# A change to a kernel

A Trainium2 kernel in Tile. Each change is traced through the code before it is run; then its result is given, and at the end why.

## The inputs

From the reference program:

~~~python
D_MODEL = 1024
BATCH = 1
SEQ = 1024
DEPTH = 2
MEM_LEN = 256
CHUNK = 64
NORM_EPS = 1e-6
GLA_HEADS = 4
GLA_DK = 64
GLA_DV = 96
GLA_RANK = 16
GLA_GATE_NORMALIZER = 16.0
GDN_HEADS = 4
GDN_DK = 96
GDN_DV = 96
GDN_CONV = 5
XA_HEADS = 4
XA_DH = 64
GLA_W = GLA_HEADS * GLA_DV
GDN_W = GDN_HEADS * GDN_DV
XA_W = XA_HEADS * XA_DH
MIX_W = GLA_W + GDN_W + XA_W
GDN_QKV_W = 2 * GDN_HEADS * GDN_DK + GDN_W
IN_SIZES = (
    GLA_HEADS * GLA_DK,
    GLA_HEADS * GLA_DK,
    GLA_W,
    GLA_W,
    2 * GLA_RANK,
    GDN_QKV_W,
    GDN_W,
    2 * GDN_HEADS,
    2 * GDN_HEADS,
    XA_W,
    XA_W,
)
IN_W = sum(IN_SIZES)
kernel_name = "hymba_gla_gdn_memxattn_encoder"
_drawn_inputs = setup_inputs
def setup_inputs(seed: int = 0) -> dict:
    key = jax.random.key(seed)
    ks = jax.random.split(key, 20)
    f32 = jnp.float32
    x = jax.random.normal(ks[0], (BATCH, SEQ, D_MODEL), f32)
    mem = jax.random.normal(ks[1], (BATCH, MEM_LEN, D_MODEL), f32)
    norm_w = 1.0 + 0.02 * jax.random.normal(ks[2], (DEPTH, D_MODEL), f32)
    w_in = jax.random.normal(ks[3], (DEPTH, D_MODEL, IN_W), f32) * D_MODEL ** -0.5
    gla_w2 = jax.random.normal(ks[4], (DEPTH, 2, GLA_RANK, GLA_HEADS * GLA_DK), f32) * GLA_RANK ** -0.5
    gla_b = 0.1 * jax.random.normal(ks[5], (DEPTH, 2, GLA_HEADS * GLA_DK), f32)
    gla_norm_w = 1.0 + 0.02 * jax.random.normal(ks[6], (DEPTH, GLA_DV), f32)
    gdn_conv_w = jax.random.normal(ks[7], (DEPTH, GDN_QKV_W, GDN_CONV), f32) * GDN_CONV ** -0.5
    gdn_a_log = jnp.log(jax.random.uniform(ks[8], (DEPTH, 2, GDN_HEADS), f32, 1.0, 16.0))
    dt = jnp.exp(jax.random.uniform(ks[9], (DEPTH, 2, GDN_HEADS), f32,
                                    math.log(1e-3), math.log(1e-1)))
    gdn_dt_bias = dt + jnp.log(-jnp.expm1(-dt))
    gdn_norm_w = 1.0 + 0.02 * jax.random.normal(ks[10], (DEPTH, GDN_DV), f32)
    mem_norm_w = 1.0 + 0.02 * jax.random.normal(ks[11], (DEPTH, D_MODEL), f32)
    xa_w_kv = jax.random.normal(ks[12], (DEPTH, D_MODEL, 2 * XA_W), f32) * D_MODEL ** -0.5
    xa_norm_w = 1.0 + 0.02 * jax.random.normal(ks[13], (DEPTH, XA_DH), f32)
    w_out = jax.random.normal(ks[14], (DEPTH, MIX_W, D_MODEL), f32) * MIX_W ** -0.5
    final_norm_w = 1.0 + 0.02 * jax.random.normal(ks[15], (D_MODEL,), f32)
    return {"x": x, "mem": mem, "norm_w": norm_w, "w_in": w_in, "gla_w2": gla_w2, "gla_b": gla_b,
            "gla_norm_w": gla_norm_w, "gdn_conv_w": gdn_conv_w, "gdn_a_log": gdn_a_log,
            "gdn_dt_bias": gdn_dt_bias, "gdn_norm_w": gdn_norm_w, "mem_norm_w": mem_norm_w,
            "xa_w_kv": xa_w_kv, "xa_norm_w": xa_norm_w, "w_out": w_out, "final_norm_w": final_norm_w}
def setup_inputs(seed=0):
    import zlib
    import numpy as np
    out = dict(_drawn_inputs(seed))
    spreads = {}
    factors = {'gla_b': 2.705,
     'gla_norm_w': 5.671,
     'gdn_norm_w': 6.135,
     'mem_norm_w': 5.153,
     'xa_norm_w': 7.341,
     'final_norm_w': 2.86}
    for name, (base, spread) in spreads.items():
        noise = np.random.default_rng([zlib.crc32(name.encode()), seed]).standard_normal(out[name].shape)
        drawn = base * np.exp(spread * noise) if base else spread * noise
        out[name] = __import__('jax').numpy.asarray(drawn.astype(out[name].dtype))
    for name, factor in factors.items():
        out[name] = (out[name] * factor).astype(out[name].dtype)
    return out
~~~

## The kernel

This version passes the check below. Parts that the changes do not touch are left out, as marked.

~~~python
import math
import numpy as np
import concourse.bass as bass
import concourse.tile as tile
from concourse import mybir
from concourse.masks import make_identity
F32 = mybir.dt.float32
F32R = mybir.dt.float32r
I32 = mybir.dt.int32
BF16 = mybir.dt.bfloat16
AF = mybir.ActivationFunctionType
ALU = mybir.AluOpType
AX = mybir.AxisListType
MT = bass.MemoryType
P = 128
T = 1024
D = 1024
DEPTH = 2
NT = 8
KT = 8
HEADS = 4
HD = 96
GK = 64
MEM = 256
EPS = 1e-6
IN_W = 3376
C_GQ, C_GK, C_GV, C_GZ, C_LR = 0, 256, 512, 896, 1280
C_QKV, C_DZ, C_DB, C_DA, C_XQ, C_XZ = 1312, 2464, 2848, 2856, 2864, 3120
NEG = -30000.0
FILL = 1900
LAG = 2
PRE_D = 24
INV0 = 20000
INV = 6000
CUT = 30
MIX0 = 4
DEN0 = 3
ORD = (4, 3, 5, 2, 6, 1, 7, 0)
class Kern:
    def __init__(self, tc, a, out):
        self.tc = tc
        self.nc = tc.nc
        self.a = a
        self.out = out
        self.flip = 0
    def pool(self, name, bufs=1, side=None, space=None):
        kw = dict(name=name, bufs=bufs)
        if space is not None:
            kw["space"] = space
        if space is not MT.DRAM:
            kw["reuse_waits"] = "tile"
        if side is not None:
            kw["side"] = side
        cm = self.tc.tile_pool(**kw)
        p = cm.__enter__()
        p_close = lambda: cm.__exit__(None, None, None)
        return p, p_close
    def act(self, out, in_, func=AF.Copy, **kw):
        return self.nc.scalar.activation(out, in_, func, **kw)
    def tt(self, out, a, b, op):
        return self.nc.vector.tensor_tensor(out, a, b, op=op)
    def ptt(self, out, a, b, op):
        return self.nc.gpsimd.tensor_tensor(out, a, b, op=op)
    def pin(self, i):
        self.tc.keep_in_program_order(i)
        return i
    def mat(self, *args, **kw):
        return self.pin(self.nc.tensor.matmul(*args, **kw))
    def tpose(self, *args, **kw):
        return self.pin(self.nc.tensor.transpose(*args, **kw))
    def sigmoid(self, out, x):
        self.act(out, x, AF.Exp, scale=-1.0)
        self.act(out, out, AF.Ln, bias=self.epsb(1.0, out))
        self.act(out, out, AF.Exp, scale=-1.0)
    def evac(self, out, in_):
        self.flip ^= 1
        if self.flip:
            self.act(out, in_)
        else:
            self.nc.vector.tensor_copy(out, in_)
    def rstd(self, out, ss, n, eps=EPS, mul=1.0):
        m2 = 1.0 / (mul * mul)
        self.act(out, ss, AF.Ln, scale=m2 / n, bias=self.epsb(m2 * eps, out))
        self.act(out, out, AF.Exp, scale=-0.5)
    def epsb(self, v, like):
        n = like.shape[0]
        return self.consts[round(v, 12)][0:n, :]
    def setup(self):
        nc = self.nc
        nc.scalar.preload_act_table_set("natural_log_exp_and_others")
        self.C, c0 = self.pool("C", side="left")
        C = self.C
        self.ident = C.tile([P, P], F32, name="ident")
# ... lines 94 to 96 left out
        for v in (EPS, EPS * HD, 1.0):
            key = round(v, 12)
            if key not in self.consts:
                t = C.tile([P, 1], F32, name=f"cst{len(self.consts)}")
                nc.vector.memset(t, v)
                self.consts[key] = t
        self.gB = C.tile([P, P], F32, name="gB")
        self.egc = C.tile([P, NT, 8], F32, name="egc")
        self.ekend = C.tile([P, NT, 8], F32, name="ekend")
        self.dec = C.tile([P, 2, NT, 8], F32, name="dec")
        self.nalog = C.tile([P, 8], F32, name="nalog")
        self.dtb = C.tile([P, 8], F32, name="dtb")
        self.convw = C.tile([P, 9, 5], F32, name="convw")
        self.onw = C.tile([P, KT], F32, name="onw")
        self.M = [C.tile([P, 4, NT, 64], F32, name=f"M{d}") for d in range(2)]
        self.DR, c1 = self.pool("DR", space=MT.DRAM)
        self.PS, c2 = self.pool("PS", space=MT.PSUM)
        self.closers = [c2, c1, c0]
    def psum(self, **bufs):
        p, close = self.pool("PX", space=MT.PSUM)
        self.PX, self.bufs = p, bufs
        return close
    def ps(self, tag, shape):
        tag = self.alias.get(tag, tag)
        if tag == "mm":
            return self.mm(shape)
        return self.PX.tile(shape, F32, tag=tag, name=tag, bufs=self.bufs[tag])
    def mm(self, shape=(P, 512)):
        return self.PS.tile(list(shape), F32, tag="mm", name="mm", bufs=2)
    def tr(self, shape=(P, 4, 128)):
        return self.ps("tr", list(shape))
    def split_w(self, pool, src, shape, tag, bufs):
        hi = pool.tile(shape, F32R, tag=tag + "h", name=tag + "h", bufs=bufs)
        raw = pool.tile(shape, F32, tag=tag + "l", name=tag + "r", bufs=bufs + 1)
        lo = pool.tile(shape, F32R, tag=tag + "l", name=tag + "l", bufs=bufs + 1)
        self.nc.sync.dma_start(raw, src)
        self.act(hi, raw)
        self.ptt(lo, raw, hi.bitcast(F32), ALU.subtract)
        return hi, lo
    def mm3(self, out, ah, al, bh, bl, first, last):
        mm = self.mat
        mm(out, ah, bh, start=first, stop=False)
        mm(out, ah, bl, start=False, stop=False)
        mm(out, al, bh, start=False, stop=last)
    def layer(self, l, xin, xout):
        self.sa, self.sb = ("left", "right") if l % 2 == 0 else ("right", "left")
        self.phase_norm(l, xin)
        self.phase_proj(l)
        self.phase_mix(l, xin, xout)
    def norm_rows(self, x, w_bc, out, junk, ss):
        self.act(junk, x, AF.Square, accum_out=ss)
        self.rstd(ss, ss, x.shape[-1])
        self.nc.vector.scalar_tensor_tensor(out, x, ss[:, 0:1], w_bc, op0=ALU.mult, op1=ALU.mult)
    def phase_norm(self, l, xin):
        nc = self.nc
        a = self.a
        self.Hp, self.closeH = self.pool("H", side=self.sa)
        self.W, self.closeW = self.pool("W", side=self.sa)
        N0, closeN0 = self.pool("N0", side=self.sb)
        self.Hh, self.Hl = [[None, None] for _ in range(4)], [[None, None] for _ in range(4)]
        for h in range(2):
            for k in range(4):
                self.Hh[k][h] = self.Hp.tile([P, 2, 512], F32R, name=f"Hh{k}{h}")
                self.Hl[k][h] = self.Hp.tile([P, 2, 512], F32R, name=f"Hl{k}{h}")
        self.lr_d = self.DR.tile([32, T], F32, tag="lrd", name="lr_d")
        closePX = self.psum(tr=2)
        x0 = N0.tile([P, D], F32, name="x0")
        nw = N0.tile([P, D], F32, name="nw")
        junk = N0.tile([P, D], BF16, name="junk")
        xs = {}
        def load(t):
            xs[t] = x0 if t == ORD[0] else N0.tile([P, D], F32, tag="x", name="x", bufs=3)
            nc.sync.dma_start(xs[t], xin[t])
# ... lines 170 to 174 left out
        for k in range(4):
            hi = N0.tile([P, 2, 432], F32R, name=f"w0h{k}")
            raw = N0.tile([P, 2, 432], F32, tag=f"w0l{k + 1}", name=f"w0r{k}", bufs=1)
            ks = slice(2 * k, 2 * k + 2)
            nc.sync.dma_start(raw[:, :, 48:432], win[:, ks, C_GV:C_GV + 384])
            nc.sync.dma_start(raw[:, :, 0:32], win[:, ks, C_LR:C_LR + 32])
            nc.sync.dma_start(raw[:, :, 32:48], win[:, ks, C_DB:C_DB + 16])
            w0h.append(hi)
            w0r.append(raw)
        self.ba = N0.tile([P, NT, 16], F32, name="ba")
        nc.sync.dma_start(self.convw, a["gdn_conv_w"][l].rearrange("(f p) j -> p f j", p=P))
# ... lines 186 to 190 left out
        self.vg = self.DR.tile([NT, P, 384], F32, tag="vg", name="vg")
        lr_tok = N0.tile([P, NT, 32], F32, name="lr_tok")
        def rows(t):
# ... lines 194 to 196 left out
            ss = N0.tile([P, 1], F32, tag="ss", name="ss", bufs=2)
            self.norm_rows(x, nw, x, junk, ss)
            for g in range(2):
# ... lines 200 to 203 left out
                for j in range(2):
# ... lines 205 to 207 left out
                    self.tt(self.Hl[kp][half][:, :, cs], src,
                            self.Hh[kp][half][:, :, cs].bitcast(F32), ALU.subtract)
        def first(t):
            half, tt = t // 4, t % 4
            cs = slice(tt * 128, tt * 128 + 128)
            p0 = self.mm()
            for kp in range(4):
                for j in range(2):
                    self.mm3(p0[:, 0:432], self.Hh[kp][half][:, j, cs], self.Hl[kp][half][:, j, cs],
                             w0h[kp][:, j, :], w0l[kp][:, j, :], kp + j == 0, kp == 3 and j == 1)
            nc.vector.tensor_copy(self.ba[:, t, :], p0[:, 32:48])
            nc.vector.tensor_copy(lr_tok[:, t, :], p0[:, 0:32])
            v_sb = N0.tile([P, 384], F32, tag="v_sb", name="v_sb", bufs=2)
# ... lines 221 to 224 left out
        for k in range(4):
            self.act(w0h[k], w0r[k])
            lo = N0.tile([P, 2, 432], F32R, tag=f"w0l{k}", name=f"w0l{k}", bufs=1)
            self.tt(lo, w0r[k], w0h[k].bitcast(F32), ALU.subtract)
            w0l.append(lo)
        for t in range(NT):
            if t + 2 < NT:
# ... lines 232 to 238 left out
        for g in range(2):
# ... lines 240 to 242 left out
            lr = N0.tile([32, 4, P], F32, tag="lr", name="lr", bufs=2)
# ... lines 244 to 248 left out
    def gates_a(self, N0):
# ... lines 250 to 256 left out
        def sm(name):
            return N0.tile([P, NT, 8], F32, name=name)
        e = sm("g_e")
        self.act(e, b_, AF.Exp, scale=-1.0)
# ... lines 261 to 266 left out
        self.act(y, y, AF.Exp, scale=-1.0)
# ... lines 268 to 282 left out
    def gates_b(self, N0):
        nc = self.nc
        g, beta = self.g, self.beta
        def tri(name, base, cm, pat):
            t = N0.tile([P, P], F32, name=name)
            nc.gpsimd.memset(t, 0.0)
            for h in range(2):
                s = slice(h * 64, h * 64 + 64)
                nc.gpsimd.memset(t[s, s], 1.0)
                nc.gpsimd.affine_select(
                    out=t[s, s], in_=t[s, s], pattern=[[pat, 64]],
                    compare_op=ALU.is_ge, fill=0.0, base=base, channel_multiplier=cm)
            return t
# ... lines 296 to 300 left out
        for h in range(2):
            t = N0.tile([P, P], F32, name=f"half{h}")
# ... lines 303 to 320 left out
        rows = N0.tile([64, 2, P], F32, name="rows")
        self.act(rows[:, 0, :], pt[0:64, 0, :])
        self.act(rows[:, 1, :], pt[0:64, 0, :], AF.Exp)
        self.gcr_d = self.DR.tile([NT, 8, P], F32, tag="gcr", name="gcr_d")
        self.row_d = self.DR.tile([NT, 8, P], F32, tag="rowd", name="row_d")
        nc.sync.dma_start(self.gcr_d.rearrange("t i c -> (t i) c"), rows[:, 0, :])
        nc.sync.dma_start(self.row_d.rearrange("t i c -> (t i) c"), rows[:, 1, :])
    def start_dense(self, l):
        self.qg = self.DR.tile([2, P, T], F32, tag="qg", name="qg")
        self.kg = self.DR.tile([2, P, T], F32, tag="kg", name="kg")
        self.xq = self.DR.tile([2, P, T], F32, tag="xq", name="xq")
        self.zT = self.DR.tile([8, P, T], F32, tag="zT", name="zT")
# ... lines 333 to 342 left out
        self.dense = self.dense_gen(l, items)
        self.tiles = 0
# ... lines 345 to 347 left out
        split = lambda i: self.split_w(self.W, win[:, :, items[i][0]:items[i][0] + 128], [P, KT, 128], "w", 2)
# ... lines 349 to 367 left out
    def pull(self, ns):
        while ns > 0:
            c = next(self.dense, None)
            if c is None:
                return
            ns -= c
    def upto(self, tiles):
        while self.tiles < tiles:
            next(self.dense)
    def spill(self, dst, func=AF.Copy, scale=1.0):
        st = {}
        def sink(half, ps):
            if half == 0:
                st["s"] = self.W.tile([P, T], F32, tag="sp", name="sp", bufs=1)
            s = st["s"]
            sh = s[:, half * 512:half * 512 + 512]
            if func == AF.Silu:
                self.act(sh, ps)
                g = self.W.tile([P, 512], F32, tag="sg", name="sg", bufs=1)
# ... lines 387 to 393 left out
    def conv_sink(self, f):
        nc = self.nc
        st = {}
        def sink(half, ps):
            if half == 0:
                st["pad"] = pad = self.ST.tile([P, T + 4], F32, tag="pad", name="pad", bufs=2)
                st["acc"] = self.ST.tile([P, T], F32, tag="acc", name="acc", bufs=3)
# ... lines 401 to 413 left out
    def conv_t(self, f, dst):
        acc = self.conv_out.pop(f)
        for g in range(2):
            ps = self.tr()
            for j in range(4):
                t = g * 4 + j
                self.tpose(ps[:, j, :], acc[:, t * 128:t * 128 + 128], self.ident)
            self.evac(dst[:, g * 4:g * 4 + 4, :], ps)
    def l2norm(self, ST, tok, mul):
        for g in range(4):
            v = tok[:, g * 2:g * 2 + 2, :].rearrange("p t (h d) -> p (t h) d", h=4)
            sq = ST.tile([P, T], F32, tag="acc", name="sq", bufs=3)[:, 0:8 * HD].rearrange("p (t d) -> p t d", d=HD)
            ss = ST.tile([P, 8], F32, tag="ssq", name="ssq", bufs=2)
            self.act(sq, v, AF.Square)
            self.nc.vector.tensor_reduce(ss, sq, op=ALU.add, axis=AX.X)
            self.rstd(ss, ss, 1.0, mul=mul)
            self.tt(v, v, ss.unsqueeze(2).to_broadcast([P, 8, HD]), ALU.mult)
    def back_t(self, tok, h, dst):
        nc = self.nc
        for g in range(2):
            ps = self.tr()
            for j in range(4):
                self.tpose(ps[0:HD, j, :], tok[:, g * 4 + j, h * HD:h * HD + HD], self.ident)
            self.evac(dst[:, g * 512:g * 512 + 512].rearrange("p (a b) -> p a b", a=4), ps[0:HD])
    def phase_proj(self, l):
# ... lines 439 to 441 left out
        ST = self.ST
        KTp, closeKT = self.pool("KT", side=self.sb)
        closePX = self.psum(tr=2, cp=2, kv=2)
        N = self.decays(GC)
        self.kv_d = self.DR.tile([2, NT, P, 384], F32, tag="kvd", name="kv_d")
        self.qd_d = self.DR.tile([2, HD, 4, T], F32, tag="qdd", name="qd_d")
        kT = [KTp.tile([HD, T], F32, name=f"kT{h}") for h in range(4)]
        qT = KTp.tile([HD, 4, T], F32, name="qT")
        tok = lambda: ST.tile([P, NT, 384], F32, tag="tok", name="tok", bufs=1)
        def v_out(i):
            v = ST.tile([P, NT, P], F32, tag="v_t", name="v_t", bufs=1)
            self.conv_t(6 + i, v)
            nc.sync.dma_start(self.kv_d[1, :, :, i * 128:i * 128 + 128].rearrange("t p c -> p t c"), v)
        U = 1290
# ... lines 456 to 482 left out
        for h in range(4):
            self.back_t(q_tok, h, qT[:, h, :])
            for d in range(2):
                row = ST.tile([P, T], F32, tag="acc", name="row", bufs=3)[0:HD]
                nc.sync.dma_start(row.rearrange("p (t c) -> p t c", t=NT),
                                  self.row_d[:, d * 4 + h].unsqueeze(0).to_broadcast([HD, NT, P]))
                self.ptt(row, row, qT[:, h, :], ALU.mult)
                nc.sync.dma_start(self.qd_d[d, :, h], row)
            self.pull(U)
        for _ in self.phase_a(N, kT, qT, KTp):
            self.pull(U)
        closeKT()
        self.closeST()
        SX, self.closeSX = self.pool("SX", side=self.sb)
        for g in self.invert(l, N, SX):
            self.pull(g)
        closePX()
    def decays(self, GC):
        nc = self.nc
        cap = GC.tile([P, 2, 64], F32, name="cap")
# ... lines 503 to 509 left out
        N = GC.tile([P, 4, NT, 2, 64], F32, name="N")
        gsrc = self.gcr_d.rearrange("t (d h) (f c) -> h f (t d) c", d=2, f=2)
        for h in range(4):
# ... lines 513 to 518 left out
            bshape = [P, NT, 2, 64]
            self.ptt(r, r, gcs.unsqueeze(3).to_broadcast(bshape), ALU.subtract)
            self.tt(r, r, cap.unsqueeze(1).to_broadcast(bshape), ALU.min)
            self.act(r, r, AF.Exp)
            self.ptt(r, r, bts.unsqueeze(3).to_broadcast(bshape), ALU.mult)
        return N
    def phase_a(self, N, kT, qT, SA):
        nc = self.nc
        qkd = self.DR.tile([4, P, NT, 2, 64], F32, tag="qkd", name="qkd")
        self.qkd = qkd
        for h in range(4):
            qk = SA.tile([P, NT, 2, 64], F32, tag="qk", name="qk", bufs=2)
            for g in range(2):
# ... lines 532 to 541 left out
                e = N[:, h, ts]
                self.tt(qk[:, ts], ps[:, :, 1, :].unsqueeze(2).to_broadcast(sh), e, ALU.mult)
                self.tt(e, ps[:, :, 0, :].unsqueeze(2).to_broadcast(sh), e, ALU.mult)
                yield
            nc.sync.dma_start(qkd[h], qk)
    def invert(self, l, N, SX):
        nc = self.nc
        U = SX.tile([P, 2, 32, 32], F32, name="U")
        kv = self.mem_kv(l, SX)
        next(kv)
        Nv = N.rearrange("p h t d (e c) -> p d e (h t) c", e=2)
        turn = lambda v, d: v.rearrange("p s c -> p c s") if d == 0 else v
# ... lines 554 to 557 left out
        X = SX.tile([P, 2, 32, 32], F32, name="X")
# ... lines 559 to 562 left out
        X2 = SX.tile([P, 2, 32, n2], F32, name="X2")
# ... lines 564 to 566 left out
        for j in range(31, 0, -1):
            c0 = max(j - CUT, 0)
            w = n2 - c0
            tmp = SX.tile([P, 2, 32, n2], F32, tag="tmp2", name="tmp2", bufs=1)
            tv = tmp[:, :, 0:j, 0:w]
            sh = [P, 2, j, w]
            self.ptt(tv, U[:, :, 0:j, j:j + 1].to_broadcast(sh), X2[:, :, j:j + 1, c0:].to_broadcast(sh), ALU.mult)
            self.ptt(X2[:, :, 0:j, c0:], X2[:, :, 0:j, c0:], tv, ALU.subtract)
        for j in range(CUT - 1, 0, -1):
            w = CUT - j
            tmp = SX.tile([P, 2, 256], F32, tag="tmp", name="tmp", bufs=1)
            tv = tmp[:, :, 0:j * w].rearrange("p b (s c) -> p b s c", s=j)
            sh = [P, 2, j, w]
            self.tt(tv, U[:, :, 0:j, j:j + 1].to_broadcast(sh), X[:, :, j:j + 1, j:CUT].to_broadcast(sh), ALU.mult)
            self.tt(X[:, :, 0:j, j:CUT], X[:, :, 0:j, j:CUT], tv, ALU.subtract)
        self.act(X[:, :, :, CUT:], X2)
        FT = [SX.tile([P, 4, NT, 32], F32, name=f"FT{d}") for d in range(2)]
        fl = lambda v: v.rearrange("p h t c -> p (h t) c")
        for d in range(2):
            M = self.M[d]
# ... lines 587 to 596 left out
        for g in range(2):
# ... lines 598 to 609 left out
            Y = SX.tile([P, 4, 4, 32], F32, tag="Y", name="Y", bufs=2)
# ... lines 611 to 621 left out
            for d in range(2):
                for f in range(2):
                    rf = f * 64 + d * 32
                    oc = slice((1 - d) * 32, (1 - d) * 32 + 32)
                    self.act(self.M[d][rf:rf + 32, :, g * 4:g * 4 + 4, oc], pz[rf:rf + 32], scale=-1.0)
            yield 1290
    def phase_mix(self, l, xin, xout):
        self.closeSX()
        self.closeGC()
        OA, closeOA = self.pool("OA", side=self.sb)
        MP, closeMP = self.pool("MP", side=self.sb)
        GP, closeGP = self.pool("GP", side=self.sb)
        closePX = self.psum(cp=2, R=1, pt=1, x=2)
        self.alias = {"ga": "x", "gb": "x", "tr": "x", "gx": "x"}
        self.oacc = [OA.tile([P, 384], F32, name=f"oa{t}") for t in range(NT)]
# ... lines 637 to 641 left out
        for _ in self.chain(MP):
            self.block += 1
            for t in range(NT):
                if t not in self.ready_at and self.tails[0] > 2 * t + 1 and self.tails[1] > 2 * (NT - 1 - t) + 1:
                    self.ready_at[t] = self.block + LAG
            ns += FILL
            while ns > 0:
                c = next(fill, 0)
                if not c:
                    ns = 0
                ns -= c
# ... lines 653 to 656 left out
        for _ in fill:
# ... lines 658 to 664 left out
    def filler(self, l, xin, xout, GP, closeGP):
        pre = self.gla_pre(l, GP)
        done = 0
        for i in range(24):
            next(pre, None)
            yield 500
            if i == 1:
                for _ in range(DEN0):
                    next(self.dense, None)
                    yield 1290
            while done < (i + 1) * PRE_D // 24 and next(self.dense, None) is not None:
                done += 1
                yield 1290
        for _ in pre:
            yield 500
        closeGP()
        self.open_mix()
        mixer = self.mixes()
        gated = 0
        for _ in range(MIX0):
            next(self.dense, None)
            yield 1290
        left = (23 - self.tiles) * 8 - 2
        done = 0
        for i in range(24):
            next(mixer)
            yield 700
            while done < (i + 1) * left // 24 and next(self.dense, None) is not None:
                done += 1
                yield 1290
        for c in self.dense:
            yield c
        self.closeW()
        self.closeH()
        self.open_out(l)
        ready = lambda i: (i < NT and self.mixed > i and
                           self.block >= self.ready_at.get(ORD[i], 1 << 30))
        can_mix = lambda: self.mixed < min(gated + 3, NT)
        for i in range(NT + 1):
            g = None
            if i:
                t = ORD[i - 1]
                if i < NT:
                    x = self.OB.tile([P, D], F32, tag="xr", name="xr", bufs=1)
                else:
                    x = self.OX.tile([P, D], F32, tag="big", name="xr", bufs=2)
                self.nc.sync.dma_start(x, xin[t])
                for u, _ in enumerate(self.out_tile(self.OB, t, x, xout)):
                    yield 1290
                    if can_mix():
                        next(mixer, None)
                        yield 700
                    if g is None and ready(i):
                        g = self.gate_tile(self.OG, ORD[i])
                        next(g)
                    elif g and u in (4, 6):
                        next(g)
                        yield 400
            while i < NT and g is None:
                if ready(i):
                    g = self.gate_tile(self.OG, ORD[i])
                    next(g)
                    for _ in range(2):
                        if can_mix():
                            next(mixer, None)
                        yield FILL
                elif can_mix():
                    next(mixer, None)
                    yield 700
                else:
                    yield 0
            if g:
                for _ in g:
                    yield 400
                    if can_mix():
                        next(mixer, None)
                        yield 700
                gated += 1
        for _ in mixer:
            pass
    def open_mix(self):
        self.OX, self.closeOX = self.pool("OX", side=self.sb)
        self.xa_setup(self.OX)
        self.gla_setup(self.OX)
        self.om, self.loaded = {}, {}
        self.mixed = 0
        self.mix_load(ORD[0])
    def open_out(self, l):
        nc = self.nc
        self.OG, self.closeOG = self.pool("OG", side=self.sb)
        self.OB, self.closeOB = self.pool("OB", side=self.sa)
        nc.sync.dma_start(self.onw, self.a["o_norm_w"][l])
        fw = self.OB.tile([P, D], F32, name="fw")
        self.load_wout(l, self.OB)
        self.fw = None
        if l == DEPTH - 1:
            self.fw = fw
            nc.sync.dma_start(fw, self.a["final_norm_w"].to_broadcast([P, D]))
    def mix_load(self, t):
        self.loaded[t] = self.xa_load(self.OX, t), self.gla_load(self.OX, t)
    def mixes(self):
        for i, t in enumerate(ORD):
            o = self.om[t] = self.OX.tile([P, 640], F32, tag="o", name="o", bufs=3)
            xl, gl = self.loaded.pop(t)
            x = self.xa_tile(self.OX, xl, o[:, 384:640])
            g = self.gla_tile(self.OX, gl, o[:, 0:384])
            for j, u in enumerate((x, g, x, g, x, x, g, x)):
                next(u, None)
                if j == 6 and i + 1 < NT:
                    self.mix_load(ORD[i + 1])
                if j == 7:
                    self.mixed = i + 1
                yield
    def prep_load(self, MP, d, t):
        kv = MP.tile([P, 2, 384], F32, tag="kv", name="kv", bufs=2)
        self.nc.sync.dma_start(kv, self.kv_d[:, t].rearrange("k p c -> p k c"))
        return kv
    def prep(self, MP, d, t, kv):
        nc = self.nc
        ds = slice(d * 4, d * 4 + 4)
        M = self.M[d]
        qk = MP.tile([P, 4, 64], F32, tag="qk", name="qkt", bufs=4)
# ... lines 787 to 790 left out
        ke = MP.tile([P, 4, HD], F32, tag="ke", name="ke", bufs=2)
        self.ptt(ke, kt, b4(self.egc[:, t, ds]), ALU.mult)
        kend = MP.tile([P, 4, HD], F32, tag="kend", name="kend", bufs=4)
        self.ptt(kend, kt, b4(self.ekend[:, t, ds]), ALU.mult)
        self.nMb ^= 1
        Mb = self.Mb[self.nMb]
        for f in range(2):
            r = slice(f * 64, f * 64 + 64)
            self.act(Mb[r, :, r], M[r, :, t, :])
        return dict(kend=kend, qk=qk, ke=ke, vt=vt, Mb=Mb)
    def prep_units(self, MP, d, t, p):
        nc = self.nc
        ke, vt, Mb = p["ke"], p["vt"], p["Mb"]
        u = MP.tile([P, 4, HD], F32, tag="u", name="u", bufs=3)
        wq = MP.tile([HD, 4, 2, P], F32, tag="wq", name="wq", bufs=3)
        nc.sync.dma_start(wq.rearrange("p h f c -> p h (f c)")[:, :, 64:192], self.qd_d[d, :, :, t * 128:t * 128 + 128])
        p.update(u=u, wq=wq)
        def units():
            pu = self.ps("pt", [P, 4, HD])
            for h in range(4):
                self.mat(pu[:, h, :], Mb[:, h, :], vt[:, h, :], start=True, stop=True)
            self.evac(u, pu)
            yield
            pw = self.ps("pt", [HD, 4, P])
            for h in range(4):
                self.mat(pw[:, h, :], ke[:, h, :], Mb[:, h, :], start=True, stop=True)
            self.evac(wq.rearrange("p h f (a c) -> p h (f a) c", a=2)[:, :, 0:4:3, :],
                      pw.rearrange("p h (f c) -> p h f c", f=2))
            yield
        return units()
    def chain(self, MP):
        S = [None, None]
        self.nMb = 0
        self.Mb = [MP.tile([P, 4, P], F32, name=f"Mb{i}") for i in range(2)]
# ... lines 825 to 833 left out
        tile_of = lambda d, i: i if d == 0 else NT - 1 - i
        def ahead():
            if order:
                d, i = order.pop(0)
                loads[(d, i)] = self.prep_load(MP, d, tile_of(d, i))
        def scale(d, i):
            if i < NT:
                preps[(d, i)] = self.prep(MP, d, tile_of(d, i), loads.pop((d, i)))
        def load(d, i):
            if i < NT:
                units.append(self.prep_units(MP, d, tile_of(d, i), preps[(d, i)]))
        def unit():
            while units:
                if next(units[0], 1) is None:
                    return
                units.pop(0)
        st = [{}, {}]
        def head(d, n):
# ... lines 852 to 857 left out
            if S[d] is not None:
# ... lines 859 to 861 left out
                vn = MP.tile([P, 4, HD], F32, tag=f"vn{d}", name="vn", bufs=1)
                self.tt(vn[r], pp["u"][r], cp[r], ALU.subtract)
                vnr = vn[r]
                if n < 2 * NT - 1:
                    dS = MP.tile([HD, 4, HD], F32, tag=f"S{d}", name=f"S{d}", bufs=2)
                    dec = self.dec[0:HD, f, t, d * 4:d * 4 + 4]
                    self.ptt(dS, S[d], dec.unsqueeze(2).to_broadcast([HD, 4, HD]), ALU.mult)
                    st[d]["dS"] = dS
            st[d].update(cp=cp, vnr=vnr, first=S[d] is None)
        def tail(d, n):
            pp = preps[(d, n // 2)]
# ... lines 873 to 877 left out
            if n < 2 * NT - 1:
                R = self.ps("R", [P, 4, HD])
                for h in range(4):
                    self.mat(R[0:HD, h, :], pp["kend"][r, h, :], vnr[:, h, :], start=True, stop=True)
                if first:
                    Sn = MP.tile([HD, 4, HD], F32, tag=f"S{d}", name=f"S{d}", bufs=2)
# ... lines 884 to 888 left out
            for h in range(4):
                self.mat(cp[ro, h, :], pp["qk"][r, h, :], vnr[:, h, :],
                         start=first and h == 0, stop=h == 3, skip_group_check=True)
            oa = self.oacc[t][r]
            if (t, f) not in arrived:
                arrived.add((t, f))
                self.act(oa.rearrange("p (h d) -> p h d", h=4), cp[ro])
            else:
                og = MP.tile([P, 4, HD], F32, tag="og", name="og", bufs=1)
# ... lines 898 to 900 left out
        N2 = 2 * NT
        ahead(), ahead()
        scale(0, 0)
        load(0, 0)
        yield
        while units:
            unit()
            yield
        ahead()
        for n in range(N2 + 2):
            if n % 2 == 0:
                scale(1, n // 2), scale(0, n // 2 + 1)
            if n < N2:
                head(0, n)
# ... lines 915 to 924 left out
            if 0 < n <= N2:
                head(1, n - 1)
                while units:
                    unit()
                if n % 2:
                    ahead(), ahead()
                yield
            if n % 2 == 0:
                load(1, n // 2), load(0, n // 2 + 1)
    def gla_pre(self, l, G):
        nc = self.nc
        a = self.a
        one = G.tile([P, 512], F32, name="one")
        nc.gpsimd.memset(one, 1.0)
        nc.gpsimd.memset(one[:, 0:512:128], 0.0)
        lrT = G.tile([32, T], F32, name="lrT")
        nc.sync.dma_start(lrT, self.lr_d)
        w2 = G.tile([32, 2, 256], F32, name="w2")
# ... lines 943 to 945 left out
        gb = G.tile([P, 2, 2], F32, name="gb")
        nc.sync.dma_start(gb, a["gla_b"][l].rearrange("d (q p) -> p d q", p=P))
        self.ge_d = self.DR.tile([4, 2, P, T], F32, tag="ged", name="ge_d")
        self.s_d = self.DR.tile([NT, 4, P, HD], F32, tag="sd", name="s_d")
        groups = [(pr, d, hf) for pr in range(2) for d in range(2) for hf in ((0, 1), (1, 0))[d]]
        st = {}
        def gate(pr, d, hf):
            fresh = hf == d
            if fresh:
                st["pm", pr, d] = G.tile([P, NT], F32, tag="pm", name="pm", bufs=2)
                st["pl", pr, d] = G.tile([P, NT], F32, tag="pl", name="pl", bufs=2)
                st["f", pr, d] = G.tile([P, NT], F32, tag="ff", name="ff", bufs=2)
            pm, pl, f = (st[x, pr, d] for x in ("pm", "pl", "f"))
            cs = slice(hf * 512, hf * 512 + 512)
            qk = G.tile([P, 2, 512], F32, tag="qkin", name="qkin", bufs=1)
# ... lines 961 to 965 left out
            m = G.tile([P, 512], F32, tag="gm", name="gm", bufs=1)
            nc.vector.tensor_scalar(m, ps, bias, 0.0, op0=ALU.add, op1=ALU.min)
            e = G.tile([P, 512], F32, tag="ge", name="ge", bufs=1)
# ... lines 969 to 972 left out
            pc = G.tile([P, 512], F32, tag="gp", name="gp", bufs=1)
# ... lines 974 to 987 left out
            qe = G.tile([P, 2, 512], F32, tag="qe", name="qe", bufs=3)
# ... lines 989 to 996 left out
            else:
                f0, f1 = ((1, 5), (5, 8))[hf]
                self.tt(f[:, f0:f1], pl[:, f0:f1], pm[:, f0 - 1:f1 - 1], ALU.add)
            self.act(f[:, f0:f1], f[:, f0:f1], AF.Exp, scale=1.0 / 16)
            st["qe"] = st.get("qe", []) + [qe]
        def state(pr, d, hf):
            qe = st["qe"].pop(0)
            f = st["f", pr, d]
            U = st.pop("U", None) if hf != d else None
            v = G.tile([P, 4, 2, HD], F32, tag="gv", name="gv", bufs=1)
# ... lines 1007 to 1013 left out
            kt = G.tile([P, 4, P], F32, tag="kt", name="kt", bufs=1)
            self.evac(kt, kp)
            yield
            R = self.ps("gx", [P, 4, HD])
# ... lines 1018 to 1022 left out
            sb = G.tile([P, 4, HD], F32, tag="sb", name="sb", bufs=1)
            for t in order:
                j = t % 4
                if U is not None:
                    tp = t - 1 if d == 0 else t + 1
                    nc.vector.tensor_scalar(sb[:, j, :], U, f[:, tp:tp + 1], None, op0=ALU.mult)
                else:
                    nc.gpsimd.memset(sb[:, j, :], 0.0)
                Un = G.tile([P, HD], F32, tag="U", name="U", bufs=2)
                if U is None:
                    nc.vector.tensor_copy(Un, R[:, j, :])
                else:
                    self.tt(Un, R[:, j, :], sb[:, j, :], ALU.add)
                U = Un
# ... lines 1037 to 1051 left out
    def gla_setup(self, G):
        nc = self.nc
        self.mask = []
        for nm, cm, pat in (("mF", -1, 1), ("mB", 1, -1)):
            m = G.tile([P, P], F32, name=nm)
            nc.gpsimd.memset(m, 1.0)
            nc.gpsimd.affine_select(out=m, in_=m, pattern=[[pat, P]], compare_op=ALU.is_ge, fill=0.0,
                                    base=0, channel_multiplier=cm)
            self.mask.append(m.bitcast(I32))
        self.Ab = [G.tile([P, 4, P], F32, name=f"A{d}") for d in range(2)]
        for d in range(2):
            nc.gpsimd.memset(self.Ab[d], 0.0)
    def gla_load(self, G, t):
        nc = self.nc
        qk = G.tile([P, 4, 2, P], F32, tag="gqk", name="gqk", bufs=1)
        nc.sync.dma_start(qk.rearrange("p h e c -> p (h e) c"),
                          self.ge_d[:, :, :, t * 128:t * 128 + 128].rearrange("h e p c -> p (h e) c"))
        vt = G.tile([P, 4, HD], F32, tag="gv", name="gv", bufs=1)
        nc.sync.dma_start(vt.rearrange("p h d -> p (h d)"), self.vg[t])
        S = G.tile([P, 4, HD], F32, tag="gS", name="gS", bufs=1)
        nc.sync.dma_start(S, self.s_d[t].rearrange("h p c -> p h c"))
        return qk, vt, S
    def gla_tile(self, G, loaded, o):
        qk, vt, S = loaded
# ... lines 1076 to 1082 left out
        A = G.tile([P, 4, P], F32, tag="As", name="As", bufs=1)
# ... lines 1084 to 1090 left out
    def mem_kv(self, l, XP):
        nc = self.nc
        a = self.a
        mT = XP.tile([P, KT, MEM], F32, name="mT")
        mw = XP.tile([P, D], F32, name="mw")
        return self.mem_units(l, XP, mT, mw)
    def mem_units(self, l, XP, mT, mw):
        nc = self.nc
# ... lines 1099 to 1102 left out
        for m in range(2):
            x = XP.tile([P, D], F32, tag="mx", name="mx", bufs=2)
            nc.sync.dma_start(x, a["mem"][0, m * 128:m * 128 + 128, :])
            junk = XP.tile([P, D], BF16, tag="junk", name="mj", bufs=1)
            ss = XP.tile([P, 1], F32, tag="ss", name="mss", bufs=2)
            self.act(junk, x, AF.Square, accum_out=ss)
            self.rstd(ss, ss, D)
            self.act(x, x, scale=ss[:, 0:1])
            self.ptt(x, x, mw, ALU.mult)
            xs.append(x)
        yield 0
# ... lines 1114 to 1121 left out
        self.mkv = self.DR.tile([P, 4, MEM], F32, tag="mkv", name="mkv")
        kv = XP.tile([P, 4, MEM], F32, tag="mx", name="kv", bufs=2)
        for e in range(2):
            ps = [self.ps("kv", [P, MEM]) for _ in range(2)]
            for c in range(2):
                w = XP.tile([P, 4, 256], F32, tag="wkv", name="wkv", bufs=2)
                nc.sync.dma_start(w, wkv[:, 4 * c:4 * c + 4, e * 256:e * 256 + 256])
                for j in range(4):
                    k = 4 * c + j
                    for i in range(2):
                        if e == 0:
                            x, y = w[:, j, i * 128:i * 128 + 128], mT[:, k, :]
                        else:
                            x, y = mT[:, k, i * 128:i * 128 + 128], w[:, j, :]
                        self.mat(ps[i], x, y, start=k == 0, stop=k == KT - 1)
                yield 1290
            for i in range(2):
                self.act(kv[:, e * 2 + i, :], ps[i])
        nc.sync.dma_start(self.mkv, kv)
    def xa_setup(self, XP):
        mkv = XP.tile([P, 4, MEM], F32, name="mkv")
        self.nc.sync.dma_start(mkv, self.mkv)
        self.mkT, self.mv = mkv[:, 0:2, :], mkv[:, 2:4, :]
    def xa_load(self, XP, t):
        xq = XP.tile([P, 2, P], F32, tag="xq", name="xq", bufs=1)
        self.nc.sync.dma_start(xq, self.xq[:, :, t * 128:t * 128 + 128].rearrange("q p c -> p q c"))
        return xq
    def xa_tile(self, XP, xq, o):
        nc = self.nc
        mkT, mv = self.mkT, self.mv
        sc = 64 ** -0.5
        pe = XP.tile([P, 4, MEM], F32, tag="big", name="pe", bufs=2)
        sm = XP.tile([P, 4], F32, tag="xsm", name="xsm", bufs=2)
        mx = XP.tile([P, 4], F32, tag="xmx", name="xmx", bufs=2)
        for hh in range(2):
# ... lines 1157 to 1161 left out
            nc.vector.tensor_reduce(mx[:, hs], psc, op=ALU.max, axis=AX.X)
            nc.vector.tensor_scalar(mx[:, hs], mx[:, hs], -sc, None, op0=ALU.mult)
            for pr in range(2):
                i = hh * 2 + pr
                self.act(pe[:, i, :], psc[:, pr, :], AF.Exp, scale=sc, bias=mx[:, i:i + 1],
                         accum_out=sm[:, i:i + 1])
            yield
        nc.vector.reciprocal(sm, sm)
        pT = XP.tile([P, 4, 2, P], F32, tag="big", name="pT", bufs=2)
# ... lines 1171 to 1183 left out
        self.tt(o.rearrange("p (q h d) -> p h q d", q=2, h=2),
                po.rearrange("p (h q) d -> p h q d", h=2),
                sm.rearrange("p (h q) -> p h q", h=2).unsqueeze(3).to_broadcast([P, 2, 2, 64]), ALU.mult)
        yield
    def load_wout(self, l, pool):
        nc = self.nc
        wo = self.a["w_out"][l].rearrange("(k p) c -> p k c", p=P)
        self.wo = [[None] * KT for _ in range(2)]
        LAG_W = 6
        raws = []
        def raw(i):
            if i + LAG_W < 2 * KT:
                return pool.tile([P, 512], F32, tag=f"wol{i + LAG_W}", name=f"wor{i}", bufs=1)
            j = i + LAG_W - 2 * KT
            if j % 2 == 0:
                tag, n, where = (("xr", 1, pool), ("oh", 2, self.OG), ("ol", 2, self.OG))[j // 2]
                raws.append(where.tile([P, D], F32, tag=tag, name=f"wor{i}", bufs=n))
            return raws[-1][:, j % 2 * 512:j % 2 * 512 + 512]
        for c in range(2):
            for k in range(KT):
                i = c * KT + k
                hi = pool.tile([P, 512], F32R, name=f"woh{c}{k}")
                r = raw(i)
                lo = pool.tile([P, 512], F32R, tag=f"wol{i}", name=f"wol{i}", bufs=1)
                nc.sync.dma_start(r, wo[:, k, c * 512:c * 512 + 512])
                self.act(hi, r, scale=self.onw[:, k:k + 1])
                nc.vector.scalar_tensor_tensor(lo, r, self.onw[:, k:k + 1], hi.bitcast(F32),
                                               op0=ALU.mult, op1=ALU.subtract)
                self.wo[c][k] = (hi, lo)
    def gate_tile(self, OX, t):
        nc = self.nc
        om, oa = self.om.pop(t), self.oacc[t]
        z = OX.tile([P, KT, P], F32, tag="z", name="z", bufs=1)
        nc.sync.dma_start(z, self.zT[:, :, t * 128:t * 128 + 128].rearrange("k p c -> p k c"))
        sq = self.OX.tile([P, D], F32, tag="big", name="osq", bufs=2)
        ss = OX.tile([P, 12], F32, tag="oss", name="oss", bufs=2)
        self.act(sq[:, 0:640], om, AF.Square)
        self.act(sq[:, 640:1024], oa, AF.Square)
        h4 = lambda v: v.rearrange("p (h d) -> p h d", h=4)
        groups = ((om[:, 0:384], sq[:, 0:384], ss[:, 0:4]), (oa, sq[:, 640:1024], ss[:, 8:12]),
                  (om[:, 384:640], sq[:, 384:640], ss[:, 4:8]))
        for _, q, s in groups:
            nc.vector.tensor_reduce(s, h4(q), op=ALU.add, axis=AX.X)
        nc.vector.tensor_scalar(ss[:, 4:8], ss[:, 4:8], HD / 64.0, None, op0=ALU.mult)
        self.rstd(ss, ss, HD)
        for v, _, s in groups:
            self.tt(h4(v), h4(v), s.unsqueeze(2).to_broadcast([P, 4, v.shape[1] // 4]), ALU.mult)
        cols = [v[:, c:c + 128] for v, _, _ in groups for c in range(0, v.shape[1], 128)]
        yield
        oh = OX.tile([P, KT, P], F32R, tag="oh", name="oh", bufs=2)
        ol = OX.tile([P, KT, P], F32R, tag="ol", name="ol", bufs=2)
        self.oT = getattr(self, "oT", {})
        self.oT[t] = (oh, ol)
        for g in range(2):
            gs = slice(g * 4, g * 4 + 4)
            ps = self.tr()
            for j in range(4):
                k = g * 4 + j
                self.tpose(ps[:, j, :], cols[k], self.ident)
            self.tt(z[:, gs, :], ps, z[:, gs, :], ALU.mult)
            self.act(oh[:, gs, :], z[:, gs, :])
            self.ptt(ol[:, gs, :], z[:, gs, :], oh[:, gs, :].bitcast(F32), ALU.subtract)
            yield
    def out_tile(self, OX, t, x, xout):
        nc = self.nc
        oh, ol = self.oT.pop(t)
        for c in range(2):
            cs = slice(c * 512, c * 512 + 512)
            ps = self.mm()
            for k in range(KT):
                wh, wl = self.wo[c][k]
                self.mm3(ps, oh[:, k, :], ol[:, k, :], wh, wl, k == 0, k == KT - 1)
                if k % 2 and k < KT - 1:
                    yield
            self.tt(x[:, cs], ps, x[:, cs], ALU.add)
            yield
        if self.fw is not None:
            junk = self.OX.tile([P, D], F32, tag="big", name="ojunk", bufs=2)
            fs = OX.tile([P, 1], F32, tag="ofs", name="ofs", bufs=2)
            self.norm_rows(x, self.fw, x, junk, fs)
        (nc.gpsimd if t == ORD[-1] else nc.scalar).dma_start(xout[t], x)
def build(tc, a, out):
# ... lines 1266 to 1269 left out
    for l in range(DEPTH):
        if l == DEPTH - 1:
            dst = xo
        else:
            dst = k.DR.tile([NT, P, D], F32, name=f"xres{l}")
# ... lines 1275 to 1278 left out
_INS = ["x", "mem", "norm_w", "w_in", "gla_w2", "gla_b", "gdn_conv_w", "gdn_a_log", "gdn_dt_bias",
        "mem_norm_w", "xa_w_kv", "w_out", "final_norm_w"]
def kernel(**inputs):
# ... lines 1282 to 1287 left out
    onw = _np.concatenate([_np.tile(inputs["gla_norm_w"], (1, 4)), _np.tile(inputs["gdn_norm_w"], (1, 4)),
                           _np.tile(inputs["xa_norm_w"], (1, 4))], axis=1)
    ins["o_norm_w"] = _np.ascontiguousarray(onw.reshape(DEPTH, KT, P).transpose(0, 2, 1))
    ins["final_norm_w"] = ins["final_norm_w"].reshape(1, D)
    nc = _bacc.Bacc("TRN2", target_bir_lowering=False, num_devices=1)
    arrays, aps = {}, {}
    for name, arr in ins.items():
        arrays[f"in_{name}_dram"] = arr
        aps[name] = nc.dram_tensor(f"in_{name}_dram", arr.shape, _mybir.dt.from_np(arr.dtype),
                                   kind="ExternalInput").ap()
    out = nc.dram_tensor("out_0_dram", (1, T, D), _mybir.dt.float32, kind="ExternalOutput").ap()
    with _tile.TileContext(nc, schedule_with_timeline_sim=True) as tc:
        build(tc, aps, out)
    r = _run(nc, [arrays], core_ids=[0])
    return r.results[0]["out_0_dram"]
~~~

## The check

Each version is built for the chip and then run in the instruction-level simulator with its race detector on. The run must end, and the outputs must be finite and agree with the reference within bounds. A version can fail by a data race, a semaphore race, a deadlock, NaN or inf, wrong values, a read of memory that it has not written, or a refusal by the build. The simulator fills memory that was never written with NaN and refuses most reads of bytes that still belong to an earlier tile. Tile gives a tile its slot at its first write; tiles of one tag take their slots in the order in which the code first writes them, while other ready work may be reordered; a deadlock over slots is found when the kernel is built. The race detector takes semaphore waits and drains, with what follows from them, as order. Queue order serves between TensorE's matmuls and transposes, except in the row-tile case below; on another engine it does not order a compute instruction's write after an earlier compute instruction's read, whatever the distance. It also counts as data races, when nothing orders them, two engines on one PSUM bank and 32-partition quadrant, reads included; two matmuls from different row tiles of one tiling mode into one bank and quadrant; and two Pool instructions in which different Q7 cores both read or both write the same 16 partitions, the cores being counted from each operand's start partition. A wait on an engine's compute instruction covers its earlier compute instructions. Most reads of SBUF or PSUM bytes last written under another tensor's name are refused, padding included.

## Change 1, to the kernel above

~~~diff
--- before.py
+++ after.py
@@ -27,13 +27,16 @@
 C_GQ, C_GK, C_GV, C_GZ, C_LR = 0, 256, 512, 896, 1280
 C_QKV, C_DZ, C_DB, C_DA, C_XQ, C_XZ = 1312, 2464, 2848, 2856, 2864, 3120
 NEG = -30000.0
-FILL = 1900
+FILL = 1500
 LAG = 2
 PRE_D = 24
 INV0 = 20000
 INV = 6000
 CUT = 30
-MIX0 = 4
+MIX0 = 5
+MIXN = 20
+GAP0 = 2
+WPM = 1
 DEN0 = 3
 ORD = (4, 3, 5, 2, 6, 1, 7, 0)
 class Kern:
@@ -686,17 +689,24 @@
             yield 1290
         left = (23 - self.tiles) * 8 - 2
         done = 0
-        for i in range(24):
+        for i in range(MIXN):
             next(mixer)
             yield 700
-            while done < (i + 1) * left // 24 and next(self.dense, None) is not None:
+            while done < (i + 1) * left // MIXN and next(self.dense, None) is not None:
                 done += 1
                 yield 1290
         for c in self.dense:
             yield c
         self.closeW()
         self.closeH()
-        self.open_out(l)
+        wout = self.open_out(l)
+        for _ in range(24 - MIXN):
+            for _ in range(WPM):
+                next(wout, None)
+            next(mixer)
+            yield 700
+        while self.wo[0][KT - 1] is None:
+            next(wout)
         ready = lambda i: (i < NT and self.mixed > i and
                            self.block >= self.ready_at.get(ORD[i], 1 << 30))
         can_mix = lambda: self.mixed < min(gated + 3, NT)
@@ -709,7 +719,11 @@
                 else:
                     x = self.OX.tile([P, D], F32, tag="big", name="xr", bufs=2)
                 self.nc.sync.dma_start(x, xin[t])
+                for _ in range(2):
+                    next(wout, None)
                 for u, _ in enumerate(self.out_tile(self.OB, t, x, xout)):
+                    for _ in range(2):
+                        next(wout, None)
                     yield 1290
                     if can_mix():
                         next(mixer, None)
@@ -740,6 +754,10 @@
                         next(mixer, None)
                         yield 700
                 gated += 1
+                if i == 0:
+                    for _ in range(GAP0):
+                        next(mixer, None)
+                        yield 700
         for _ in mixer:
             pass
     def open_mix(self):
@@ -755,11 +773,11 @@
         self.OB, self.closeOB = self.pool("OB", side=self.sa)
         nc.sync.dma_start(self.onw, self.a["o_norm_w"][l])
         fw = self.OB.tile([P, D], F32, name="fw")
-        self.load_wout(l, self.OB)
         self.fw = None
         if l == DEPTH - 1:
             self.fw = fw
             nc.sync.dma_start(fw, self.a["final_norm_w"].to_broadcast([P, D]))
+        return self.load_wout(l, self.OB)
     def mix_load(self, t):
         self.loaded[t] = self.xa_load(self.OX, t), self.gla_load(self.OX, t)
     def mixes(self):
@@ -1199,17 +1217,30 @@
                 tag, n, where = (("xr", 1, pool), ("oh", 2, self.OG), ("ol", 2, self.OG))[j // 2]
                 raws.append(where.tile([P, D], F32, tag=tag, name=f"wor{i}", bufs=n))
             return raws[-1][:, j % 2 * 512:j % 2 * 512 + 512]
-        for c in range(2):
-            for k in range(KT):
-                i = c * KT + k
-                hi = pool.tile([P, 512], F32R, name=f"woh{c}{k}")
-                r = raw(i)
-                lo = pool.tile([P, 512], F32R, tag=f"wol{i}", name=f"wol{i}", bufs=1)
-                nc.sync.dma_start(r, wo[:, k, c * 512:c * 512 + 512])
-                self.act(hi, r, scale=self.onw[:, k:k + 1])
-                nc.vector.scalar_tensor_tensor(lo, r, self.onw[:, k:k + 1], hi.bitcast(F32),
-                                               op0=ALU.mult, op1=ALU.subtract)
-                self.wo[c][k] = (hi, lo)
+        tiles = [raw(i) for i in range(2 * KT)]
+        def fetch(i):
+            c, k = divmod(i, KT)
+            nc.sync.dma_start(tiles[i], wo[:, k, c * 512:c * 512 + 512])
+        def split(i):
+            c, k = divmod(i, KT)
+            r = tiles[i]
+            hi = pool.tile([P, 512], F32R, name=f"woh{c}{k}")
+            lo = pool.tile([P, 512], F32R, tag=f"wol{i}", name=f"wol{i}", bufs=1)
+            self.act(hi, r, scale=self.onw[:, k:k + 1])
+            nc.vector.scalar_tensor_tensor(lo, r, self.onw[:, k:k + 1], hi.bitcast(F32),
+                                           op0=ALU.mult, op1=ALU.subtract)
+            self.wo[c][k] = (hi, lo)
+        ahead = 2
+        for i in range(KT + ahead):
+            fetch(i)
+            if i >= ahead:
+                split(i - ahead)
+            yield
+        for i in range(KT + ahead, 2 * KT):
+            fetch(i)
+        for i in range(KT, 2 * KT):
+            split(i)
+            yield
     def gate_tile(self, OX, t):
         nc = self.nc
         om, oa = self.om.pop(t), self.oacc[t]
~~~

### Trace

1. The hunks in order.
- Constants: FILL 1900 to 1500, MIX0 4 to 5, new MIXN = 20, GAP0 = 2, WPM = 1. These change only the tracing interleave.
- `filler`: the mixer/dense loop runs 20 trips instead of 24. `wout = self.open_out(l)` is now a generator. Four trips of `next(wout)` plus `next(mixer)` follow, then `wout` is pulled until `self.wo[0][7]` exists.
- `filler` out loop: two `next(wout, None)` after the DMA into `x` (tag "xr"), and two after each unit of `out_tile`.
- `filler`: after gate 0, two unguarded `next(mixer, None)`; these touch tags "o" and "big" in OX.
- `open_out`: `fw` is loaded first, and `load_wout` is returned unstarted.
- `load_wout`: all raw tiles are declared first, then split into `fetch` and `split`, with `ahead = 2`. Tags: "wol0..15", "xr", "oh", "ol".

2. The raw tile map, with LAG_W = 6. For i = 0..9, `i + LAG_W < 16` gives tag `wol{i+6}`, bufs 1. For i = 10..15, j = 0..5:
- `tiles[10]` and `tiles[11]` are the halves of `wor10`, tag "xr" in `pool` (OB), bufs 1.
- `tiles[12]` and `tiles[13]` are `wor12`, tag "oh" in OG, bufs 2.
- `tiles[14]` and `tiles[15]` are `wor14`, tag "ol" in OG, bufs 2.
In the old code all sixteen fetch/split pairs were written inside `open_out`, before any gate or residual tile.

3. The generator by hand. `range(KT + ahead)` is i = 0..9, one yield each.
- Pull 1: fetch 0. Pull 2: fetch 1. Pull 3: fetch 2, split 0.
- Pull 7: fetch 6, split 4. Pull 10: fetch 9, split 7.
- Pull 11: fetch 10..15, then split 8. Pulls 12 to 18: split 9 to split 15.
The first pull also runs `self.wo = [[None] * KT ...]`, so the `while self.wo[0][KT - 1] is None` test sees a fresh list in both layers. Four pulls happen in the `24 - MIXN` loop. The `while` then takes pulls 5 to 10 and stops once split 7 sets `wo[0][7]`. Fetches 10..15 are not yet written when the out loop starts.

4. Do the "wol" tags still cycle? Tag `wol6` holds `wor0`, then `lo` of split 6. `wor0` is written at pull 1 and read at pull 3; `wol6` lo is written at pull 9. Tag `wol15` holds `wor9` (fetch pull 10, read pull 12), then lo at pull 18. In general raw i is read by split i before split i+6 writes into its slot. Each write order puts the raw tile first, so these tags form no cycle.

5. Mixer counts. The mixer takes 20 + 4 = 24 steps, the same three tiles as before, so `self.mixed` = 3 and three "o" slots are held. With `gated` = 0, `can_mix` is false. After gate 0, `gated += 1` runs before the two GAP0 steps, which start tile ORD[3] = 2. Its `o` slot is that of `om[4]`, whose last readers are the transposes in `gate_tile`, already written. The two steps are `x` and `g`, leaving `pe` live on "big" with one slot spare. The bodies of `xa_tile` and `gla_tile` are partly left out. Nothing printed here blocks.

6. Trip i = 0 of the out loop. `if i:` is false, so `wout` is not pulled. `gate_tile` for tile 4 writes `oh[:, gs, :]` and `ol[:, gs, :]`: slot 1 of 2 on each tag. They are read by `out_tile` in trip 1.

7. Trip i = 1, t = 4. The lines are
`x = self.OB.tile([P, D], F32, tag="xr", name="xr", bufs=1)` and `self.nc.sync.dma_start(x, xin[t])`.
This DMA is the first write on tag "xr" in OB. The `tile()` call for `wor10` came earlier, at pull 1, but a slot goes to a tile at its first write. So `x` takes the only "xr" slot. Next, `for _ in range(2): next(wout, None)` runs pull 11 (fetch 10, 11, 12, 13, 14, 15, split 8) and pull 12 (split 9). Fetch 10 is the first write of `wor10`, second on tag "xr". It can have the slot only after `x` is released.

8. When is `x` released? Its accessors in `out_tile` are `self.tt(x[:, cs], ps, x[:, cs], ALU.add)` for c = 0 and c = 1, `norm_rows` in the last layer, and `dma_start(xout[t], x)`. The add for c = 1 reads `ps`, which needs `mm3` for k = 0..7 with `wh, wl = self.wo[1][k]`. `wo[1][2]` comes from split 10 and `wo[1][3]` from split 11. Both read `wor10`: `self.act(hi, r, scale=...)` with `r = tiles[10]` and `r = tiles[11]`.

9. The chain, link by link.
- fetch 10 waits for the release of `x` (tag "xr", bufs 1).
- The release of `x` waits for the store `xout[4]`, which waits for the c = 1 add.
- The c = 1 add waits for the matmuls of k = 2, which read `woh12` and `wol10`.
- Those are written by split 10, which waits for fetch 10.
Is there a line that breaks it? Tiles of one tag are first written in the order the code writes them, so the scheduler cannot move fetch 10 ahead of the DMA into `x`. The tag has `bufs=1` in both calls. The cycle is closed, whatever the schedule. In the old code fetch 10 and 11 and their splits were written before the DMA into `x`, so the order on the tag was `wor10`, then `x`.

10. Does tracing fail before scheduling? `out_tile` yields at u = 0, 1, 2 (k = 1, 3, 5) and u = 3 (after the c = 0 add). After u = 0: pulls 13, 14 (splits 10, 11). After u = 1: splits 12, 13. After u = 2: splits 14, 15. The c = 1 loop begins after u = 3, when all of `wo[1]` is set, so no `None` is unpacked. Python tracing completes and the cycle reaches the scheduler.

11. Tags "oh" and "ol". `wor12` and `wor14` take slot 2 at pull 11, while tile 4's `oh`/`ol` hold slot 1. Gate tile 3 can be created from u = 0 and writes `oh`/`ol` at u = 4 at the earliest, after splits 12..15 are written. Taken alone, these tags would recycle cleanly.

12. Operands and space. `act` and `scalar_tensor_tensor` keep their SBUF operands, and `onw` is loaded in `open_out` before pull 1. OG and OB open four mixer steps earlier, still after `closeW` and `closeH`; the tags and sizes are unchanged. The total cannot be formed from the printed lines. The new `left` count depends on `dense_gen`, which is partly left out; `for c in self.dense` drains the rest either way.

13. Weighing. The "xr" cycle of step 9 is certain on every schedule and already arises in layer 0, at trip i = 1. No earlier fault appears in the printed lines. A deadlock over slots is found when the kernel is built, so the forecast is a build that stops on this cycle, which counts as a deadlock.

Verdict before the run: it deadlocks (chance of passing: 4 in 100).

### Result

The version deadlocked.

~~~text
DeadlockException: Deadlock detected!
Tile wor10_4865 (needed by I-5085, InstDMACopy from kernel.py::1223) is waiting for a slot of tag 'xr' of pool 'OB' (bufs=1); all of that tag's slots are held by xr_5083.
Tile z_5465 (needed by I-5466, InstDMACopy from kernel.py::1248) is waiting for a slot of tag 'z' (without tag= or offset=, a tile's tag is its name) of pool 'OG' (bufs=1); all of that tag's slots are held by z_5161.
Tile xq_5604 (needed by I-5605, InstDMACopy from kernel.py::1165) is waiting for a slot of tag 'xq' (without tag= or offset=, a tile's tag is its name) of pool 'OX' (bufs=1); all of that tag's slots are held by xq_5316.
Tile gqk_5606 (needed by I-5607, InstDMACopy from kernel.py::1085) is waiting for a slot of tag 'gqk' (without tag= or offset=, a tile's tag is its name) of pool 'OX' (bufs=1); all of that tag's slots are held by gqk_5318.
Tile gv_5608 (needed by I-5609, InstDMACopy from kernel.py::1088) is waiting for a slot of tag 'gv' (without tag= or offset=, a tile's tag is its name) of pool 'OX' (bufs=1); all of that tag's slots are held by gv_5320.
Tile gS_5610 (needed by I-5611, InstDMACopy from kernel.py::1090) is waiting for a slot of tag 'gS' (without tag= or offset=, a tile's tag is its name) of pool 'OX' (bufs=1); all of that tag's slots are held by gS_5322.
If the tiles on a line above must be live at the same time, raise bufs= for their tag or give some of them another tag.
  line 1330, in kernel: with _tile.TileContext(nc, schedule_with_timeline_sim=True) as tc:
~~~

## Trying a fix

Steps 7 to 9 found this: `wor10_4865` at I-5085 is fetch 10, and `xr_5083`, the residual `x` of trip 1, holds the single "xr" slot. The repair has to put fetch 10 ahead of the DMA into `x`. The other five waits follow.

~~~diff
--- before.py
+++ after.py
@@ -719,7 +719,7 @@
                 else:
                     x = self.OX.tile([P, D], F32, tag="big", name="xr", bufs=2)
-                self.nc.sync.dma_start(x, xin[t])
                 for _ in range(2):
                     next(wout, None)
+                self.nc.sync.dma_start(x, xin[t])
                 for u, _ in enumerate(self.out_tile(self.OB, t, x, xout)):
                     for _ in range(2):
~~~

In trip 1, pull 11 now writes fetch 10 before `x`, so `wor10` takes "xr" first. Its readers, splits 10 and 11, come at pulls 13 and 14 and need nothing of `x`, so the slot comes free. Tags "oh" and "ol" hold two tiles each, as their bufs allow. No space is added. Remaining risk: a later wait on "big" or "x", in lines partly left out, that this deadlock hid. Chance of passing: 80 in 100.

The patched version passed the check.

The pass confirms that writing fetch 10 before the DMA into `x` cures the slot cycle, and that no deadlock on "big" or "x" lay hidden behind it; the patched version was not run on a chip. The splits stay deferred. In trip 1 `x` must wait for splits 10 and 11, as it also did before the change. That order is not the only possible repair, as "has to" above says: the message also names more slots or another tag, for which the space cannot be judged from the printed lines. Pulling `wout` once more before the out loop would also write fetch 10 before `x`, with less deferral. None of these was run.

## Why change 1 failed

The deciding rule comes from the check's description of Tile: a slot is given at the first write, and tiles of one tag are first written in code order, so the early `tile()` call for the staging tile reserved nothing.

Before the change, `open_out` ran the whole of `load_wout`, so every fetch and split stood in the code before the first residual DMA. The `while` guard of the change covers only `wo[0]` and does not keep that order.

On a chip. The build stops while the instructions are being ordered, so no program exists and nothing reaches a chip.

The trace in hindsight. Steps 3, 7 and 9 decided the case and hold: the pulls stop at 10 before the out loop, `x` is first written on its tag, and the deferred fetch closes the cycle. Step 5 rested on the left-out parts of `xa_tile` and `gla_tile`, and step 12 on `dense_gen` and an unformed space total; the patched version passed, so neither hid a second fault there. The message lists no wait on "wol", "oh", "ol", "o" or "big", which agrees with steps 4, 5 and 11. It does not name the layer, so "layer 0" in step 13 rests on the code.

To carry over. When the first write of a tile that shares a tag moves later in the code, as into a generator here, find which tiles of that tag are now written before it and whether they hold all of its slots, since the `tile()` call reserves nothing. Then check whether the release that it waits for depends on data that passes through the waiting tile.
